# A change to a kernel

A Trainium2 kernel in raw Bass. Each change is traced through the code before it is run; then its result is given, and at the end why.

## The inputs

From the reference program:

~~~python
D_MODEL = 1024
BATCH = 1
SEQ = 512
DEPTH = 1
D_MIX = D_MODEL
ATT_WIDTH = D_MIX // 2
HGRN_WIDTH = D_MIX - ATT_WIDTH
ATT_HEADS = 4
ATT_VDIM = ATT_WIDTH // ATT_HEADS
ATT_QKDIM = ATT_VDIM // 2
HGRN_HEADS = 4
HGRN_VDIM = HGRN_WIDTH // HGRN_HEADS
HGRN_EXPAND = 128
HGRN_FDIM = HGRN_HEADS * HGRN_EXPAND
N_GROUPS = 4
EXPERTS_PER_GROUP = 8
TOP_K = 2
D_EXPERT = 512
ROPE_THETA = 10000.0
NORM_EPS = 1e-6
SUBLN_EPS = 1e-5
Q_BLOCK = 128
CHUNK = 64
IN_COLS = 3 * ATT_WIDTH + 3 * HGRN_FDIM + 2 * HGRN_WIDTH
kernel_name = 'hymba_diffattn_hgrn2_hmoe_encoder'
_drawn_inputs = setup_inputs
def setup_inputs(seed: int = 0) -> dict:
    key = jax.random.key(seed)
    ks = jax.random.split(key, 20)
    f32 = jnp.float32
    nrm = lambda k, shp, s: jax.random.normal(k, shp, f32) * s
    L, D, G, E, F = DEPTH, D_MODEL, N_GROUPS, EXPERTS_PER_GROUP, D_EXPERT
    return {
        'x': nrm(ks[0], (BATCH, SEQ, D), 1.0),
        'w_in': nrm(ks[1], (L, D, IN_COLS), D ** -0.5),
        'w_out': nrm(ks[2], (L, D_MIX, D), D_MIX ** -0.5),
        'g_mix': 1.0 + nrm(ks[3], (L, D), 0.02),
        'lam_params': nrm(ks[4], (L, 4, ATT_QKDIM), 0.1),
        'subln_g': 1.0 + nrm(ks[5], (L, ATT_VDIM), 0.02),
        'hgrn_gnorm_g': 1.0 + nrm(ks[6], (L, HGRN_VDIM), 0.02),
        'hgrn_lb': nrm(ks[7], (2, L + 1, HGRN_FDIM), 0.1),
        'g_ffn': 1.0 + nrm(ks[8], (L, D), 0.02),
        'w_gr': nrm(ks[9], (L, D, G), D ** -0.5),
        'b_gr': nrm(ks[10], (L, G), 0.01),
        'w_er': nrm(ks[11], (L, G, D, E), D ** -0.5),
        'b_er': nrm(ks[12], (L, G, E), 0.01),
        'w_gate': nrm(ks[13], (L, G, E, D, F), D ** -0.5),
        'w_up': nrm(ks[14], (L, G, E, D, F), D ** -0.5),
        'w_down': nrm(ks[15], (L, G, E, F, D), F ** -0.5),
        'g_final': 1.0 + nrm(ks[16], (D,), 0.02),
    }
def setup_inputs(seed=0):
    import zlib
    import numpy as np
    out = dict(_drawn_inputs(seed))
    spreads = {}
    factors = {'lam_params': 91.472,
     'subln_g': 8.564,
     'hgrn_gnorm_g': 12.247,
     'hgrn_lb': 6.718,
     'b_gr': 24.059,
     'b_er': 19.931,
     'g_final': 23.401,
     'g_ffn': 5.352}
    for name, (base, spread) in spreads.items():
        noise = np.random.default_rng([zlib.crc32(name.encode()), seed]).standard_normal(out[name].shape)
        drawn = base * np.exp(spread * noise) if base else spread * noise
        out[name] = __import__('jax').numpy.asarray(drawn.astype(out[name].dtype))
    for name, factor in factors.items():
        out[name] = (out[name] * factor).astype(out[name].dtype)
    return out
~~~

## The kernel

This version passes the check below. Parts that the changes do not touch are left out, as marked.

~~~python
from contextlib import ExitStack
import concourse.bass as bass
import numpy as np
from concourse import mybir
ALU = mybir.AluOpType
ACT = mybir.ActivationFunctionType
F32 = mybir.dt.float32
I32 = mybir.dt.int32
X = mybir.AxisListType.X
P = 128
T = 512
D = 1024
NT = T // P
NK = D // P
H = 4
HD = 128
QD = 64
SLICES = 8
NG, NE, NX = 4, 8, 32
F = 512
# ... lines 21 to 30 left out
def small_constants():
# ... lines 32 to 36 left out
    named = {
        "ident": np.eye(P),
# ... lines 39 to 43 left out
        "key4": every(np.arange(NG, 0, -1)),
# ... lines 45 to 51 left out
    at, n = {}, 0
    for name, a in named.items():
        at[name] = (n, a.shape[1])
        n += a.shape[1]
    return np.concatenate([np.asarray(a, np.float32) for a in named.values()], 1), at
# ... lines 57 to 70 left out
def slot_rows():
    token = np.arange(T).reshape(NT, P).T
    rows = np.zeros((P, NT, 2, 4), np.int32)
    rows[..., 0] = token[:, :, None]
    rows[..., 1] = 2 * token[:, :, None] + np.arange(2)
# ... lines 76 to 86 stand in the diff
    scratch_t = nc.dram_tensor("slot_table", [TABW * CAP, 4], I32, kind="Internal").ap()
    scratch_y = nc.dram_tensor("pair_rows", [2 * T, D], F32, kind="Internal").ap()
    w_in = a["w_in"][0].rearrange("(k p) (s h c) -> k p s h c", p=P, s=SLICES, h=H)
    w_out = a["w_out"][0].rearrange("(k p) n -> p k n", p=P)
    w_gate = a["w_gate"][0].rearrange("g e (p k) f -> (g e) p (k f)", p=P)
    w_up = a["w_up"][0].rearrange("g e (p k) f -> (g e) p (k f)", p=P)
    w_down = a["w_down"][0].rearrange("g e (p k) d -> (g e) p (k d)", p=P)
    x_tiles = a["x"][0].rearrange("(j p) d -> p j d", p=P)
    out_tiles = out[0].rearrange("(j p) d -> p j d", p=P)
    ctx = ExitStack()
    with ctx:
        KB = 1024
        base = (nc.sbuf_base + 31) // 32 * 32
        end = nc.sbuf_usable_end - base
        def region(start, stop):
            cursor = [start]
            def place(name, shape, dt=F32):
                size = 4 * int(np.prod(shape))
                at = cursor[0]
                cursor[0] += (size + 31) // 32 * 32
                assert cursor[0] <= stop, (name, cursor[0], stop)
                return nc.alloc_sbuf_tensor_at(name, [P, *shape], dt, offset=base + at)
            return place
        x_sb = region(0, 16 * KB)("x_sb", [NT, D])
        mixer_x = region(0, 16 * KB)
        decay = mixer_x("decay", [2, 8, P])
        ke = mixer_x("ke", [2, 7, P])
        hT = region(16 * KB, 32 * KB)("hT", [NK, T])
        WE = 3 * NK * F
        ring_at = region(32 * KB, 128 * KB)
        ring = [ring_at(f"ring{p}", [WE]) for p in range(2)]
        front0 = region(32 * KB, 80 * KB)
# ... lines 119 to 125 left out
        kend = front0("kend", [2, P])
        state = front0("state", [P])
        front1 = region(80 * KB, 128 * KB)
        w_sb = front1("w_sb", [NK * SLICES * P])
        qk = front1("qk", [NT, 2 * HD])
# ... lines 131 to 136 stand in the diff
        g_ffn = keep("g_ffn_sb", [D])
        g_fin = keep("g_fin_sb", [D])
        cols = keep("cols", [NK + 2])
        lam = keep("lam", [8])
        stat = keep("stat", [64])
        br = keep("br", [NG + NX])
# ... lines 143 to 150 left out
        shared = 128 * KB + sum(
            (4 * n + 31) // 32 * 32 for n in
            (sum(n for _, n in const_at.values()), D, D, NK + 2, 8, 64, NG + NX, TABW * 4, NT * 8, NT * 2,
             MAXB - NX + 1, 2, 2, 2, 8))
        front2 = region(shared, end)
        catT = front2("catT", [2 * H, T])
        qe = front2("qe", [3, 8, P])
        x2_pad = front2("x2_pad", [KB])
        lb1 = x2_pad[:, :].rearrange("p (d n) -> p d n", d=2)
        sg = front2("sg", [NT, 4, P])
        lb = front2("lb", [2, H * HD])
# ... lines 162 to 164 left out
        square = front2("square", [D])
# ... lines 166 to 170 left out
        route_at = region(shared + 32 * KB, end)
        x2 = region(shared + 16 * KB, shared + 32 * KB)("x2", [NT, D])
        moe = region(shared, shared + 32 * KB)
        xg = [moe(f"xg{p}", [D]) for p in range(2)]
        xT = [moe(f"xT{p}", [NK, CAP]) for p in range(2)]
# ... lines 176 to 178 left out
        ysb = [moe(f"ysb{p}", [D]) for p in range(2)]
        wr = region(shared, shared + 16 * KB)
        logit = route_at("logit", [NT, NG + NX])
# ... lines 182 to 189 left out
        ps = ctx.enter_context(nc.psum_tensor("ps", [P, 8, 512], F32))
# ... lines 191 to 193 left out
        ident, before, ones = cc("ident"), cc("before"), cc("ones")
        router = wr("router", [NK, NG + NX])
        def sem(name):
            return ctx.enter_context(nc.semaphore(name))
        const_in = sem("const_in")
        x_in = sem("x_in")
# ... lines 200 to 206 stand in the diff
        slots_out = sem("slots_out")
        tab_in = sem("tab_in")
        gate_in = [sem(f"gate_in{p}") for p in range(2)]
        up_in = [sem(f"up_in{p}") for p in range(2)]
        down_in = [sem(f"down_in{p}") for p in range(2)]
        gathered = [sem(f"gathered{p}") for p in range(2)]
# ... lines 213 to 218 left out
        x_rstd = sem("x_rstd")
# ... lines 220 to 224 left out
        p0_left = sem("p0_left")
        p1_left = sem("p1_left")
        roped = sem("roped")
        gated = sem("gated")
        logged = sem("logged")
        taken = sem("taken")
        turned_ps = sem("turned_ps")
# ... lines 232 to 237 left out
        att_pv = sem("att_pv")
# ... lines 239 to 248 left out
        chunk_ps = sem("chunk_ps")
        chunk_o = sem("chunk_o")
        chunk_s = sem("chunk_s")
        head_sq = sem("head_sq")
        head_rstd = sem("head_rstd")
        head_norm = sem("head_norm")
# ... lines 255 to 260 stand in the diff
        f_normed = sem("f_normed")
        f_turned = sem("f_turned")
        f_turned_sb = sem("f_turned_sb")
        logits_ps = sem("logits_ps")
        route = sem("route")
        route_exp = sem("route_exp")
        ranked = sem("ranked")
        routed = sem("routed")
        idx_ready = sem("idx_ready")
        sidx_ready = sem("sidx_ready")
# ... lines 271 to 275 left out
        hid_done = sem("hid_done")
# ... lines 277 to 286 left out
        block = ctx.enter_context(nc.Block())
        N_CONST = 10
        STEPS = 8
        chunk_of = lambda i: i if i < NT else 2 * NT - 1 - i
        s_before = lambda i: i - (i > NT - 1)
# ... lines 292 to 297 stand in the diff
            for j in range(NT):
                sp.dma_start(x_sb[:, j, :], x_tiles[:, j, :]).then_inc(x_in, 16)
            sp.dma_start(cst[:, :], a["c_small"]).then_inc(const_in, 16)
            sp.dma_start(cols[:, 0:NK], a["g_mix"][0].rearrange("(k p) -> p k", p=P),
                         allow_slow_non_contiguous=True).then_inc(const_in, 16)
            sp.dma_start(cols[:, NK:NK + 1], a["subln_g"][0].rearrange("(p o) -> p o", o=1),
                         allow_slow_non_contiguous=True).then_inc(const_in, 16)
            sp.dma_start(cols[:, NK + 1:NK + 2], a["hgrn_gnorm_g"][0].rearrange("(p o) -> p o", o=1),
                         allow_slow_non_contiguous=True).then_inc(const_in, 16)
            def load_head(h, n):
                for k in range(NK):
                    at = (2 * k + n) * 4 * P
                    sp.dma_start(w_sb[:, at:at + 4 * P].rearrange("p (s c) -> p s c", s=4),
# ... lines 311 to 314 left out
            for d in range(2):
                for r, to in ((0, lb[:, d, :]), (1, lb1[:, d, :])):
                    sp.dma_start(to, a["hgrn_lb"][d, r:r + 1, :].to_broadcast([P, H * HD])).then_inc(const_in, 16)
            sp.dma_start(br[:, 0:NG], a["b_gr"].to_broadcast([P, NG])).then_inc(const_in, 16)
# ... lines 319 to 321 left out
            sp.dma_start(br[:, NG:], a["b_er"].rearrange("l g e -> l (g e)").to_broadcast([P, NX])).then_inc(tables_in, 16)
            sp.dma_start(g_ffn[:, :], a["g_ffn"].to_broadcast([P, D])).then_inc(tables_in, 16)
            sp.dma_start(g_fin[:, :], a["g_final"].rearrange("(o n) -> o n", o=1).to_broadcast([P, D])).then_inc(tables_in, 16)
            sp.dma_start(rows[:, :, :, :].rearrange("p a b c -> p (a b c)"), a["c_rows"]).then_inc(tables_in, 16)
            sp.dma_start(scratch_t, a["c_empty"]).then_inc(table_clear, 16)
            with sp.Fori(1, H) as h:
                for n in range(2):
# ... lines 329 to 339 stand in the diff
            def load_down(p, e):
                sp.dma_start(ring[p][:, 2 * NK * F:], w_down[e]).then_inc(down_in[p], 16)
            load_in(0, 0)
            load_down(0, 0)
            sp.wait_ge(mixed, 2 * NT)
            sp.dma_start(router[:, :, 0:NG], a["w_gr"][0].rearrange("(k p) g -> p k g", p=P)).then_inc(router_in, 16)
            for g in range(NG):
# ... lines 347 to 352 stand in the diff
                sp.dma_start(scratch_h[j * P:(j + 1) * P, :], x2[:, j, :]).then_inc(rows_out, 16)
            sp.wait_ge(slots_out, 2 * NT * 16)
            by_slot = scratch_t.rearrange("(b s) w -> s b w", s=CAP)
            for half in range(2):
                sp.dma_start(tab[half * CAP:(half + 1) * CAP, :, :], by_slot).then_inc(tab_in, 16)
# ... lines 358 to 365 left out
            sp.wait_ge(routed, 1)
# ... lines 367 to 376 left out
            for j in range(NT):
                sp.wait_ge(l_out, j + 1)
                sp.dma_start(out_tiles[:, j, :], x_sb[:, j, :]).then_inc(stored, 16)
            sp.wait_ge(stored, NT * 16)
        @block.gpsimd
        def _(pool):
            def rsqrt(dst, src):
                return pool.tensor_tensor(dst, src, cc("power")[:, 0:dst.shape[-1]], ALU.pow)
            pool.wait_ge(const_in, N_CONST * 16)
            pool.wait_ge(x_sq, NT)
            pool.tensor_scalar(stat[:, 4:8], stat[:, 0:4], 1.0 / D, 1e-6, ALU.mult, ALU.add).then_inc(x_rstd, 1)
# ... lines 388 to 401 stand in the diff
                    kT = turned[:, 3 + d, c * P:(c + 1) * P]
                    pool.wait_ge(decayed, h * STEPS + i + 1)
                    if i >= 2:
                        pool.wait_ge(pairs_ps, h * STEPS + i - 1)
                        pool.wait_ge(kend_ps, h * STEPS + i - 1)
                    pool.tensor_tensor(ke[:, b, :, :], decay[:, b, 1:8, :], kT.unsqueeze(1).to_broadcast([P, 7, P]),
# ... lines 408 to 417 stand in the diff
                pool.tensor_scalar(stat[:, 40 + j:41 + j], stat[:, 36 + j:37 + j], 1.0 / D, 1e-6, ALU.mult, ALU.add).then_inc(f_rstd, 1)
                pool.wait_ge(f_rstd, 2 * j + 1)
                rsqrt(stat[:, 44 + j:45 + j], stat[:, 40 + j:41 + j]).then_inc(f_rstd, 1)
            pool.wait_ge(table_clear, 16)
            pool.wait_ge(routed, 1)
            for j in range(NT):
                for c in range(2):
                    pool.indirect_dma_start(scratch_t, bass.IndirectOffsetOnAxis(ap=pos[:, j, c:c + 1], axis=0),
                                            rows[:, j, c, :], None).then_inc(slots_out, 16)
            pool.wait_ge(tab_in, 32)
# ... lines 428 to 434 stand in the diff
                b = 2 * t + p
                pool.wait_ge(xT_ps, b + 1)
                gather(b + PREF, p)
# ... lines 438 to 444 stand in the diff
                                        ysb[p][0:CAP, :], None, bounds_check=2 * T - 1,
                                        oob_is_err=False).then_inc(scattered[p], 16)
            gather(0, 0)
            gather(1, 1)
            for p in range(2):
# ... lines 450 to 462 left out
            for j in range(NT):
                pool.wait_ge(l_sq, j + 1)
                pool.tensor_scalar(stat[:, 52 + j:53 + j], stat[:, 48 + j:49 + j], 1.0 / D, 1e-6, ALU.mult, ALU.add).then_inc(l_rstd, 1)
                pool.wait_ge(l_rstd, 2 * j + 1)
                rsqrt(stat[:, 56 + j:57 + j], stat[:, 52 + j:53 + j]).then_inc(l_rstd, 1)
        R = {}
        @block.vector
        def _(dve):
# ... lines 471 to 480 left out
            dve.tensor_reduce(lam[:, 0:2], square[:, 256:384].rearrange("p (a c) -> p a c", a=2), X, ALU.add).then_inc(prep, 1)
            dve.tensor_tensor(lb[:, :, :].rearrange("p a b -> p (a b)"), x2_pad[:, :],
                              lb[:, :, :].rearrange("p a b -> p (a b)"), ALU.subtract).then_inc(prep, 1)
            dve.wait_ge(lb_exp, 2)
            dve.tensor_scalar(lb[:, :, :], lb[:, :, :], 1.0, None, ALU.add).then_inc(prep, 1)
# ... lines 486 to 489 left out
            dve.tensor_scalar(lam[:, 4:5], lam[:, 5:6], -LAMBDA_INIT, None, ALU.add).then_inc(prep, 1)
            dve.tensor_scalar(cols[:, NK:NK + 1], cols[:, NK:NK + 1], 1.0 - LAMBDA_INIT, None, ALU.mult).then_inc(prep, 1)
            dve.wait_ge(prep, 8)
            dve.wait_ge(tables_in, 8 * 16)
            def leave_piece(g, q):
                n, j = q // NT, q % NT
                if n == 0:
# ... lines 497 to 502 left out
                    dve.wait_ge(p0_left, g * 2 * NT + 2 * (j + 1))
                    if not isinstance(g, int) and j == 0:
                        dve.wait_ge(turned_ps, g * 5 - 3)
# ... lines 506 to 512 left out
                    dve.tensor_tensor(xo, xo, turn[:, :, :], ALU.add).then_inc(roped, 1)
# ... lines 514 to 516 left out
                dve.wait_ge(p1_left, g * 3 * NT + 3 * (j + 1))
                dve.tensor_scalar(sg[:, j, :, :], sg[:, j, :, :], 1.0, None, ALU.add).then_inc(gated, 1)
                dve.wait_ge(gated, g0 + 1)
                dve.reciprocal(sg[:, j, :, :], sg[:, j, :, :]).then_inc(gated, 1)
                dve.wait_ge(gated, g0 + 2)
                dve.tensor_scalar(kk, kk, -1.0, 1.0, ALU.mult, ALU.add).then_inc(gated, 1)
                dve.tensor_tensor(sg[:, j, 0, :], sg[:, j, 0, :], vq[:, j, P:], ALU.mult).then_inc(gated, 1)
                dve.wait_ge(gated, g0 + 3)
                cols_h = slice(0, P) if isinstance(g, int) else bass.ds(g * P, P)
                dve.tensor_tensor(lbk[:, :, :], lb[:, :, cols_h], kk, ALU.mult).then_inc(gated, 1)
                dve.tensor_tensor(sg[:, j, 3, :], sg[:, j, 3, :], ig[:, j, P:], ALU.mult).then_inc(gated, 1)
                dve.wait_ge(gated, g0 + 5)
                dve.tensor_tensor(kk, kk, lbk[:, :, :], ALU.subtract).then_inc(gated, 1)
            def head(h, ahead):
# ... lines 531 to 536 stand in the diff
                    dve.tensor_reduce(mx, ps[:, 2:4, :], X, ALU.max).then_inc(att_steps, 1)
                    dve.wait_ge(att_steps, n + 1)
                    dve.tensor_scalar(nb(j), mx, -SCALE, None, ALU.mult).then_inc(att_steps, 1)
                    dve.wait_ge(att_exp, h * 2 * NT + 2 * j + 2)
                    dve.reciprocal(rl(j), al(j)).then_inc(att_steps, 1)
# ... lines 542 to 544 left out
                    dve.scalar_tensor_tensor(probs[:, j % 2, 0, :], probs[:, j % 2, 1, :], ratio, probs[:, j % 2, 0, :],
                                             ALU.mult, ALU.add).then_inc(att_steps, 1)
# ... lines 547 to 551 left out
                for i in range(STEPS):
# ... lines 553 to 561 left out
                    dve.tensor_reduce(pairs_sb[:, i % 2, :], picked[:, :, :].rearrange("p l t -> p t l"), X, ALU.add).then_inc(pairs_left, 1)
# ... lines 563 to 570 left out
                dve.tensor_tensor(sq[:, 0:4, :], oa[:, :, :], oa[:, :, :], ALU.mult).then_inc(head_sq, 1)
                dve.tensor_tensor(sq[:, 4:8, :], oh[:, :, :], oh[:, :, :], ALU.mult).then_inc(head_sq, 1)
                dve.wait_ge(head_sq, h * 4 + 2)
                dve.tensor_reduce(stat[:, 12:16], sq[:, 0:4, :], X, ALU.add).then_inc(head_sq, 1)
                dve.tensor_reduce(stat[:, 16:20], sq[:, 4:8, :], X, ALU.add).then_inc(head_sq, 1)
                leave_slot(NT + STEPS - 1)
                dve.wait_ge(head_rstd, h * 3 + 3)
                dve.tensor_tensor(oa[:, :, :], oa[:, :, :], stat[:, 28:32].unsqueeze(2).to_broadcast([P, NT, P]),
                                  ALU.mult).then_inc(head_norm, 1)
                dve.tensor_tensor(oh[:, :, :], oh[:, :, :], stat[:, 32:36].unsqueeze(2).to_broadcast([P, NT, P]),
                                  ALU.mult).then_inc(head_norm, 1)
                dve.wait_ge(taken, h * 3 + 3)
                dve.wait_ge(head_norm, h * 3 + 2)
                dve.tensor_tensor(oh[:, :, :], oh[:, :, :], gate_now[:, :, :], ALU.mult).then_inc(head_norm, 1)
                leave_slot(NT + STEPS)
            def leave_att(h, j):
                if j == 0:
                    dve.wait_ge(head_turned, h * 2)
                dve.wait_ge(att_pv, h * NT + j + 1)
                dve.tensor_scalar(oa[:, j, :], ps[:, 6 + j % 2, 0:P], rl(j)[:, 0:1], None, ALU.mult).then_inc(att_o, 1)
            def scale_q(h, i):
# ... lines 592 to 594 left out
                if i >= 3:
                    dve.wait_ge(chunk_ps, h * STEPS + i - 2)
# ... lines 597 to 601 left out
            def leave_chunk(h, i):
                d, c = i // NT, chunk_of(i)
                dve.wait_ge(chunk_ps, h * STEPS + i + 1)
                if d == 0:
                    dve.tensor_copy(oh[:, c, :], ps[:, 7, 0:P]).then_inc(chunk_o, 1)
                else:
                    dve.wait_ge(chunk_o, h * STEPS + i)
                    dve.tensor_tensor(oh[:, c, :], oh[:, c, :], ps[:, 7, 0:P], ALU.add).then_inc(chunk_o, 1)
# ... lines 610 to 612 left out
                    if i:
                        dve.wait_ge(chunk_s, h * 6 + s_before(i))
                    dve.tensor_copy(state[:, :], ps[:, 7, P:2 * P]).then_inc(chunk_s, 1)
                else:
                    dve.wait_ge(dec_kept, h * STEPS + i + 1)
# ... lines 618 to 639 stand in the diff
                ins.then_inc(route, 1)
                dve.wait_ge(route, count[0])
                if name:
# ... lines 643 to 650 stand in the diff
            gd = r_a[:, 0:NT * NG].rearrange("p (j g) -> p j g", j=NT)
            go = r_b[:, 0:NT * NG].rearrange("p (j g) -> p j g", j=NT)
            gmax, kmax, psum_g, m1, m2 = (rs[:, n:n + NT] for n in (0, 4, 8, 12, 24))
            dlt, x12, pg, w1, w2 = (rs[:, n:n + NT] for n in (16, 20, 28, 32, 36))
            step(dve.tensor_reduce(gmax, lg, X, ALU.max))
            step(dve.tensor_tensor(gd, lg, bt(t4(gmax), NT, NG), ALU.subtract), "gdiff")
# ... lines 657 to 661 left out
            first_of(go, lg, gmax, "key4", NG)
            by_group = slot[:, :, :].rearrange("p j (g e) -> p j g e", g=NG)
            for g in range(NG):
# ... lines 665 to 667 left out
            step(dve.tensor_tensor(es, by_group[:, :, 0, :], by_group[:, :, 1, :], ALU.add))
            step(dve.tensor_tensor(es, es, by_group[:, :, 2, :], ALU.add))
            step(dve.tensor_tensor(es, es, by_group[:, :, 3, :], ALU.add))
# ... lines 671 to 674 left out
            step(dve.scalar_tensor_tensor(es, o1, NEG, es, ALU.mult, ALU.add))
# ... lines 676 to 678 left out
            for c, o in ((0, o1), (1, o2)):
                for g in range(NG):
                    step(dve.tensor_tensor(po[:, c, :, g * NE:(g + 1) * NE], o, bt(go[:, :, g:g + 1], NT, NE), ALU.mult))
            step(dve.tensor_tensor(member[:, :, :], po[:, 0, :, :], po[:, 1, :, :], ALU.add), "member")
            dve.wait_ge(route_exp, 2)
            step(dve.tensor_reduce(psum_g, gd, X, ALU.add))
            step(dve.reciprocal(pg, psum_g))
            step(dve.tensor_scalar(w1, x12, 1.0, None, ALU.add))
# ... lines 687 to 692 left out
            dve.wait_ge(ranked, 1)
# ... lines 694 to 699 left out
            step(dve.tensor_reduce(nx, w7, X, ALU.add))
            ww = wide[:, :].rearrange("p (e j) -> p e j", j=NX)
            step(dve.tensor_tensor(ww, bt(nx.unsqueeze(1), NX, NX), cc("le").rearrange("p (e j) -> p e j", j=NX), ALU.mult))
            step(dve.tensor_reduce(oend, ww, X, ALU.add))
            step(dve.tensor_tensor(jump, oend, nx, ALU.subtract))
            step(dve.scalar_tensor_tensor(jump, jump, float(CAP), cc("jump0"), ALU.mult, ALU.add))
# ... lines 706 to 708 left out
            step(dve.tensor_tensor(slot[:, :, :], slot[:, :, :], bt(cc("base").unsqueeze(1), NT, NX), ALU.add))
            step(dve.tensor_tensor(slot[:, :, :], slot[:, :, :], big, ALU.add))
            for c in range(2):
                step(dve.tensor_tensor(big, po[:, c, :, :], slot[:, :, :], ALU.mult))
                step(dve.tensor_reduce(rs[:, 40 + 4 * c:44 + 4 * c], big, X, ALU.add))
                step(dve.tensor_copy(pos[:, :, c:c + 1].rearrange("p j o -> p (j o)"), rs[:, 40 + 4 * c:44 + 4 * c]))
            nov = MAXB - NX
            wo = wide[:, 0:nov * NX].rearrange("p (j e) -> p j e", e=NX)
            step(dve.tensor_tensor(wo, bt(cc("jj").unsqueeze(2), nov, NX), bt(oend.unsqueeze(1), nov, NX), ALU.is_ge))
            step(dve.tensor_reduce(rs[:, 64:64 + nov], wo, X, ALU.add))
            step(dve.tensor_scalar(rs[:, 64:64 + nov], rs[:, 64:64 + nov], float(NX - 1), None, ALU.min))
            step(dve.tensor_copy(eid[:, 0:nov], rs[:, 64:64 + nov]))
            dve.tensor_copy(eid[:, nov:nov + 1], oend[:, NX - 1:NX]).then_inc(routed, 1)
            dve.wait_ge(tab_in, 32)
            def expert(t, p, first):
# ... lines 724 to 727 left out
                dve.scalar_tensor_tensor(hid[p][CAP:P, :], ps[CAP:P, 2 + p, :], wslot[CAP:P, p, :], sl[p][CAP:P, :],
                                         ALU.mult, ALU.mult).then_inc(hid_done, 1)
# ... lines 730 to 738 left out
            dve.wait_ge(routed, 1)
# ... lines 740 to 744 left out
            for j in range(NT):
                dve.wait_ge(y_in, NT * 16)
                dve.tensor_tensor(x_sb[:, j, :], x_sb[:, j, :], y_pairs[:, j, 0, :], ALU.add).then_inc(summed, 1)
                dve.wait_ge(summed, 2 * j + 1)
                dve.tensor_tensor(x_sb[:, j, :], x_sb[:, j, :], y_pairs[:, j, 1, :], ALU.add).then_inc(summed, 1)
            for j in range(NT):
                dve.wait_ge(l_rstd, 2 * j + 2)
                dve.scalar_tensor_tensor(x_sb[:, j, :], x_sb[:, j, :], stat[:, 56 + j:57 + j], g_fin[:, :],
                                         ALU.mult, ALU.mult).then_inc(l_out, 1)
        @block.scalar
        def _(act):
            for j in range(NT):
# ... lines 757 to 759 left out
                act.activation(catT[:, 0:2, :].rearrange("p a b -> p (a b)"), x_sb[:, j, :], ACT.Square,
                               accum_out=stat[:, j:j + 1]).then_inc(x_sq, 1)
            act.wait_ge(x_rstd, 2)
            for j in range(NT):
                act.activation(x_sb[:, j, :], x_sb[:, j, :], ACT.Copy, scale=stat[:, 8 + j:9 + j]).then_inc(x_normed, 1)
# ... lines 765 to 768 left out
            for k in range(NK):
                act.wait_ge(x_turned, k + 1)
                ins = act.activation(hT[:, k, :], ps[:, k % 2, :], ACT.Copy, scale=cols[:, k:k + 1])
                ins.then_inc(head_done if k == NK - 1 else hT_ready, 1)
            def leave_piece(g, q):
                n, j = q // NT, q % NT
                bank = ps[:, j % 2, :]
                act.wait_ge(projected, g * 2 * NT + q + 1)
                if n == 0:
                    if not isinstance(g, int) and j == 0:
                        act.wait_ge(taken, g * 3 - 2)
                        act.wait_ge(turned_ps, g * 5)
                    act.activation(vq[:, j, :], bank[:, 256:512], ACT.Copy).then_inc(p0_left, 1)
                    act.activation(sg[:, j, 0, :], bank[:, 384:512], ACT.Exp, scale=-1.0).then_inc(p0_left, 1)
                    return
                if not isinstance(g, int) and j == 0:
                    act.wait_ge(taken, g * 3)
                    act.wait_ge(logged, g)
                act.activation(sg[:, j, 1:3, :], bank[:, 0:256], ACT.Exp, scale=-1.0).then_inc(p1_left, 1)
                act.activation(sg[:, j, 3, :], bank[:, 384:512], ACT.Exp, scale=-1.0).then_inc(p1_left, 1)
                act.activation(ig[:, j, :], bank[:, 256:512], ACT.Copy).then_inc(p1_left, 1)
            def head(h, ahead):
                def leave_slot(s):
                    for q in pieces_of[s] if ahead else ():
                        leave_piece(h + 1, q)
                def leave_turn(n):
                    act.wait_ge(turned_ps, h * 5 + n + 1)
                    act.activation(turned[:, n, :], ps[:, 4 + n % 4, :], ACT.Copy).then_inc(turned_sb, 1)
# ... lines 797 to 802 left out
                for j in range(NT):
# ... lines 804 to 815 left out
                    if j >= 2:
                        act.wait_ge(att_pv, h * NT + j - 1)
                    act.activation(probsT[:, j % 2, :], ps[:, 4 + j % 2, :], ACT.Copy).then_inc(probsT_sb, 1)
# ... lines 819 to 828 left out
                for i in range(STEPS):
# ... lines 830 to 832 left out
                    if i >= 2:
                        act.wait_ge(chunk_ps, h * STEPS + i - 1)
                    act.activation(kend[:, i % 2, :], ps[:, 6, 0:P], ACT.Copy).then_inc(kend_left, 1)
# ... lines 836 to 838 left out
                at = (lambda o: slice(h + o, h + o + 1)) if isinstance(h, int) else (lambda o: bass.ds(h + o, 1))
                act.activation(catT[:, at(0), :].rearrange("p a t -> p (a t)"), ps[:, 6, :], ACT.Copy,
                               scale=cols[:, NK:NK + 1]).then_inc(cat_a, 1)
                act.wait_ge(head_turned, h * 2 + 2)
                act.activation(catT[:, at(H), :].rearrange("p a t -> p (a t)"), ps[:, 7, :], ACT.Copy,
                               scale=cols[:, NK + 1:NK + 2]).then_inc(head_done, 1)
            for q in range(2 * NT):
                leave_piece(0, q)
# ... lines 847 to 860 stand in the diff
            act.activation(rs[:, 20:24], rs[:, 16:20], ACT.Exp).then_inc(route_exp, 1)
            def leave_xT(b, p):
                act.wait_ge(xT_ps, b + 1)
                act.activation(xT[p][:, :, :].rearrange("p k s -> p (k s)"), ps[:, p, :], ACT.Copy).then_inc(xT_sb, 1)
            def expert(t, p, first):
# ... lines 866 to 870 left out
                act.activation(hidT[p][:, :, :].rearrange("p k s -> p (k s)"), ps[:, 4 + p, 0:NF * CAP], ACT.Copy).then_inc(hidT_sb, 1)
# ... lines 872 to 874 left out
                act.activation(ysb[p][0:CAP, 0:F], ps[0:CAP, 6 + p, :], ACT.Copy).then_inc(y_lo, 1)
# ... lines 876 to 886 left out
            for j in range(NT):
# ... lines 888 to 890 left out
                act.activation(ring[1][:, 0:D], x_sb[:, j, :], ACT.Square, accum_out=stat[:, 48 + j:49 + j]).then_inc(l_sq, 1)
        @block.tensor
        def _(pe):
            pe.wait_ge(const_in, N_CONST * 16)
            for k in range(NK):
# ... lines 896 to 899 left out
                for j in range(NT):
                    ins = pe.transpose(ps[:, k % 2, j * P:(j + 1) * P], x_sb[:, j, k * P:(k + 1) * P], ident)
                ins.then_inc(x_turned, 1)
            def part(g, u):
                q = u // 2
                n, j = q // NT, q % NT
                if u % 2 == 0:
                    if j == 0:
                        pe.wait_ge(w_landed[n], g * NK * 16 + NK * 16)
                    if n == 0 and j < 2:
                        if not isinstance(g, int):
                            pe.wait_ge(p1_left, g * 3 * NT + 3 * (j - 1))
                    elif n == 0 or j < 2:
                        pe.wait_ge(roped, g * 4 * NT + 4 * (j - 1 + NT * n))
                    else:
                        pe.wait_ge(p1_left, g * 3 * NT + 3 * (j - 1))
                for k in range(u % 2 * NK // 2, (u % 2 + 1) * NK // 2):
                    ins = pe.matmul(ps[:, j % 2, :], hT[:, k, j * P:(j + 1) * P],
# ... lines 918 to 927 stand in the diff
                        ins = pe.transpose(ps[:, 4 + n % 4, j * P:(j + 1) * P], src, ident)
                    ins.then_inc(turned_ps, 1)
                def values(j):
                    pe.wait_ge(probsT_sb, h * NT + j + 1)
                    pe.wait_ge(taken, h * 3 + 1)
# ... lines 933 to 937 left out
                    ins.then_inc(att_pv, 1)
# ... lines 939 to 942 left out
                for j in range(NT):
# ... lines 944 to 950 left out
                    if j == 0:
                        pe.wait_ge(gated, h * 7 * NT + 7 * NT)
# ... lines 953 to 961 left out
                    for c in range(NT):
                        ins = pe.transpose(ps[:, 4 + j % 2, c * P:(c + 1) * P], probs[:, j % 2, 0, c * P:(c + 1) * P], ident)
# ... lines 964 to 977 left out
                def chunk(i):
# ... lines 979 to 981 left out
                    if i == 0:
                        pe.wait_ge(att_o, h * NT + NT)
                        pe.wait_ge(taken, h * 3 + 2)
# ... lines 985 to 993 left out
                    ins.then_inc(chunk_ps, 1)
                decay_sums(0)
                values(NT - 1)
                for i in range(STEPS):
# ... lines 998 to 1018 left out
                    pe.transpose(ps[:, 6, 0:P], ke[:, i % 2, 6, :], ident).then_inc(kend_ps, 1)
# ... lines 1020 to 1023 left out
                for n, src in enumerate((oa, oh)):
                    pe.wait_ge(head_norm, h * 3 + (1 if n == 0 else 3))
                    for j in range(NT):
                        ins = pe.transpose(ps[:, 6 + n, j * P:(j + 1) * P], src[:, j, :], ident)
                    ins.then_inc(head_turned, 1)
            pe.wait_ge(head_done, 1)
            for u in range(4 * NT):
                part(0, u)
            with pe.Fori(0, H - 1) as h:
                head(h, True)
# ... lines 1034 to 1061 stand in the diff
                    ins = pe.matmul(ps[:, 3, j * NX:(j + 1) * NX], before if i == j else ones, member[:, i, :],
# ... lines 1063 to 1069 stand in the diff
                ins.then_inc(xT_ps, 1)
            def expert(t, p, first):
                b = 2 * t + p
                pe.wait_ge(xT_sb, b + 1)
                pe.wait_ge(gate_in[p], 16 * t + 16)
                pe.wait_ge(up_in[p], 16 * t + 16)
                for k in range(NK):
                    for n in range(2):
                        ins = pe.matmul(ps[n * CAP:(n + 1) * CAP, 2 + p, :], xT[p][:, k, :],
# ... lines 1079 to 1085 stand in the diff
                ins.then_inc(hidT_ps, 1)
                pe.wait_ge(hidT_sb, b + 1)
                pe.wait_ge(down_in[p], 16 * t + 16)
                if not first:
                    pe.wait_ge(y_lo, b - 1)
                    pe.wait_ge(y_hi, b - 1)
                for k in range(NF):
                    for n in range(2):
                        at = 2 * NK * F + k * D + n * 512
                        ins = pe.matmul(ps[n * CAP:(n + 1) * CAP, 6 + p, :], hidT[p][:, k, :], ring[p][:, at:at + 512],
# ... lines 1096 to 1103 left out
            pe.wait_ge(routed, 1)
# ... lines 1105 to 1109 left out
_INS = ["x", "w_in", "w_out", "g_mix", "lam_params", "subln_g", "hgrn_gnorm_g", "hgrn_lb", "g_ffn",
        "w_gr", "b_gr", "w_er", "b_er", "w_gate", "w_up", "w_down", "g_final"]
def kernel(**inputs):
# ... lines 1113 to 1122 left out
    out = nc.dram_tensor("out_0", (1, T, D), F32, kind="ExternalOutput").ap()
# ... lines 1124 to 1126 left out
~~~

## The check

Each version is built for the chip and then run in the instruction-level simulator with its race detector on. The run must end, and the outputs must be finite and agree with the reference within bounds. A version can fail by a data race, a semaphore race, a deadlock, NaN or inf, wrong values, a read of memory that it has not written, or a refusal by the build. The simulator fills memory that was never written with NaN and refuses most reads of bytes that still belong to an earlier tile.

## Change 1, to the kernel above

~~~diff
--- before.py
+++ after.py
@@ -76,11 +76,11 @@
     empty = np.zeros((TABW * CAP, 4), np.int32)
     empty[:, 1] = NOPAIR
     return rows.reshape(P, -1), empty
-def wait_apart(eng, held, n, sem, value):
-    if not isinstance(value, int):
-        value = eng.to_reg(value)
+def wait_apart(eng, held, n, *waits):
+    waits = [(sem, v if isinstance(v, int) else eng.to_reg(v)) for sem, v in waits]
     eng.wait_ge(held, n)
-    eng.wait_ge(sem, value)
+    for sem, v in waits:
+        eng.wait_ge(sem, v)
 def encoder_block(nc, a, out):
     const_at = small_constants()[1]
     scratch_h = nc.dram_tensor("normed_rows", [T, D], F32, kind="Internal").ap()
@@ -131,6 +131,7 @@
         vq = front1("vq", [NT, 2 * HD])
         ig = front1("ig", [NT, 2 * HD])
         lng = front1("lng", [NT, 2, P])
+        x_part = region(80 * KB + 4 * NK * SLICES * P, 128 * KB)("x_part", [NT - 1, D])
         y_pairs = region(32 * KB, 64 * KB)("y_pairs", [NT, 2, D])
         keep = region(128 * KB, end)
         cst = keep("cst", [sum(n for _, n in const_at.values())])
@@ -200,7 +201,7 @@
         x_again = sem("x_again")
         tables_in = sem("tables_in")
         w_landed = [sem(f"w_landed{n}") for n in range(2)]
-        wout_in = sem("wout_in")
+        wout_in = [sem(f"wout_in{n}") for n in range(2)]
         router_in = sem("router_in")
         table_clear = sem("table_clear")
         rows_out = sem("rows_out")
@@ -255,6 +256,8 @@
         head_turned = sem("head_turned")
         cat_a = sem("cat_a")
         mixed = sem("mixed")
+        mixed_part = sem("mixed_part")
+        part_added = sem("part_added")
         residual = sem("residual")
         f_sq = sem("f_sq")
         f_rstd = sem("f_rstd")
@@ -292,6 +295,12 @@
         LAST = (NT - 1, 2 * NT - 1)
         PARTS = (2, 2, 2, 2, 1, 1, 1, 1, 1, 1, 1, 1, 0)
         parts_of = [range(sum(PARTS[:s]), sum(PARTS[:s + 1])) for s in range(len(PARTS))]
+        LAST_PARTS = (0, 2, 2, 2, 1, 1, 1, 1, 1, 1, 1, 1, 2)
+        last_parts_of = [range(sum(LAST_PARTS[:s]), sum(LAST_PARTS[:s + 1])) for s in range(len(PARTS))]
+        last_pieces_of = [[u // 2 for u in r if u % 2] for r in last_parts_of]
+        EARLY = [k for k in range(2 * H) if k % H < H - 1]
+        LATE = [k for k in range(2 * H) if k % H == H - 1]
+        part_x = lambda j: x_part[:, j, :] if j < NT - 1 else x2_pad[:, :]
         pieces_of = [[u // 2 for u in r if u % 2] for r in parts_of]
         @block.sync
         def _(sp):
@@ -329,11 +338,14 @@
                     sp.wait_ge(projected, h * 8 - 4 + 4 * n)
                     load_head(h, n)
             sp.wait_ge(projected, H * 8)
-            sp.dma_start(w_sb[:, :].rearrange("p (k n) -> p k n", k=NK), w_out).then_inc(wout_in, 16)
+            for k in EARLY + LATE:
+                sp.dma_start(w_sb[:, k * D:(k + 1) * D], w_out[:, k, :]).then_inc(wout_in[k in LATE], 16)
+            sp.wait_ge(turned_ps, 5 * H - 3)
+            sp.wait_ge(taken, 3 * H)
+            for j in range(NT):
+                sp.dma_start(part_x(j), x_tiles[:, j, :]).then_inc(x_again, 16)
             sp.wait_ge(head_done, H + 1)
             sp.wait_ge(cat_a, H)
-            for j in range(NT):
-                sp.dma_start(x_sb[:, j, :], x_tiles[:, j, :]).then_inc(x_again, 16)
             def load_in(p, e):
                 sp.dma_start(ring[p][:, 0:NK * F], w_gate[e]).then_inc(gate_in[p], 16)
                 sp.dma_start(ring[p][:, NK * F:2 * NK * F], w_up[e]).then_inc(up_in[p], 16)
@@ -347,6 +359,7 @@
                 sp.dma_start(router[:, :, NG + g * NE:NG + (g + 1) * NE],
                              a["w_er"][0, g].rearrange("(k p) e -> p k e", p=P)).then_inc(router_in, 16)
             load_in(1, 1)
+            sp.wait_ge(residual, NT)
             load_down(1, 1)
             for j in range(NT):
                 sp.wait_ge(f_normed, j + 1)
@@ -388,14 +401,11 @@
             pool.wait_ge(x_rstd, 1)
             rsqrt(stat[:, 8:12], stat[:, 4:8]).then_inc(x_rstd, 1)
             with pool.Fori(0, H) as h:
-                pool.wait_ge(att_pv, h * NT)
-                pool.wait_ge(p0_left, h * 2 * NT + 2 * NT)
+                wait_apart(pool, x_rstd, 2, (att_pv, h * NT), (p0_left, h * 2 * NT + 2 * NT))
                 pool.tensor_copy(va_now[:, :, :], vq[:, :, 0:P]).then_inc(taken, 1)
-                pool.wait_ge(chunk_ps, h * STEPS)
-                pool.wait_ge(p1_left, h * 3 * NT + 3 * NT)
+                wait_apart(pool, x_rstd, 2, (chunk_ps, h * STEPS), (p1_left, h * 3 * NT + 3 * NT))
                 pool.tensor_copy(hi_now[:, :, :], ig[:, :, 0:P]).then_inc(taken, 1)
-                pool.wait_ge(head_norm, h * 3)
-                pool.wait_ge(gated, h * 7 * NT + 7 * NT)
+                wait_apart(pool, x_rstd, 2, (head_norm, h * 3), (gated, h * 7 * NT + 7 * NT))
                 pool.tensor_copy(gate_now[:, :, :], sg[:, :, 3, :]).then_inc(taken, 1)
                 for i in range(STEPS):
                     d, c, b = i // NT, chunk_of(i), i % 2
@@ -408,10 +418,10 @@
                                        ALU.mult).then_inc(k_scaled, 1)
                     last = P - 1 if d == 0 else 0
                     pool.tensor_copy(dec[:, i:i + 1], decay[:, b, 0, last:last + 1]).then_inc(dec_kept, 1)
-                wait_apart(pool, x_rstd, 2, head_sq, h * 4 + 4)
+                wait_apart(pool, x_rstd, 2, (head_sq, h * 4 + 4))
                 pool.tensor_scalar(stat[:, 20:24], stat[:, 12:16], 1.0 / HD, 1e-5, ALU.mult, ALU.add).then_inc(head_rstd, 1)
                 pool.tensor_scalar(stat[:, 24:28], stat[:, 16:20], 1.0 / HD, 1e-6, ALU.mult, ALU.add).then_inc(head_rstd, 1)
-                wait_apart(pool, x_rstd, 2, head_rstd, h * 3 + 2)
+                wait_apart(pool, x_rstd, 2, (head_rstd, h * 3 + 2))
                 rsqrt(stat[:, 28:36], stat[:, 20:28]).then_inc(head_rstd, 1)
             for j in range(NT):
                 pool.wait_ge(f_sq, j + 1)
@@ -428,7 +438,7 @@
             pool.wait_ge(rows_out, NT * 16)
             def gather(b, p):
                 pool.tensor_copy(idx_g[0:CAP, p, :], tab[0:CAP, b, 0:1]).then_inc(idx_ready, 1)
-                wait_apart(pool, routed, 1, idx_ready, b + 1)
+                wait_apart(pool, routed, 1, (idx_ready, b + 1))
                 pool.indirect_dma_start(xg[p][0:CAP, :], None, scratch_h,
                                         bass.IndirectOffsetOnAxis(ap=idx_g[0:CAP, p, :], axis=0)).then_inc(gathered[p], 16)
             def scatter(t, p, first):
@@ -438,7 +448,7 @@
                 if not first:
                     pool.wait_ge(scattered[p], 16 * t)
                 pool.tensor_copy(idx_s[0:CAP, p, :], tab[0:CAP, b, 1:2]).then_inc(sidx_ready, 1)
-                wait_apart(pool, routed, 1, sidx_ready, b + 1)
+                wait_apart(pool, routed, 1, (sidx_ready, b + 1))
                 pool.wait_ge(y_lo, b + 1)
                 pool.wait_ge(y_hi, b + 1)
                 pool.indirect_dma_start(scratch_y, bass.IndirectOffsetOnAxis(ap=idx_s[0:CAP, p, :], axis=0),
@@ -531,6 +541,11 @@
                 def leave_slot(s):
                     for q in pieces_of[s] if ahead else ():
                         leave_piece(h + 1, q)
+                    for q in () if ahead else last_pieces_of[s]:
+                        xs = part_x(q // 2)[:, q % 2 * 512:(q % 2 + 1) * 512]
+                        dve.wait_ge(x_again, NT * 16)
+                        dve.wait_ge(mixed_part, q + 1)
+                        dve.tensor_tensor(xs, xs, ps[:, q % 2, :], ALU.add).then_inc(part_added, 1)
                 for j in range(NT):
                     n = h * 5 * NT + 5 * j
                     dve.wait_ge(scored, h * NT + j + 1)
@@ -618,22 +633,24 @@
                     dve.wait_ge(chunk_s, h * 6 + s_before(i))
                     dve.scalar_tensor_tensor(state[:, :], state[:, :], dec[:, i:i + 1], ps[:, 7, P:2 * P],
                                              ALU.mult, ALU.add).then_inc(chunk_s, 1)
+            def norm_rows(j):
+                dve.wait_ge(residual, j + 1)
+                dve.wait_ge(f_rstd, 2 * j + 2)
+                dve.scalar_tensor_tensor(x2[:, j, :], x_sb[:, j, :], stat[:, 44 + j:45 + j], g_ffn[:, :],
+                                         ALU.mult, ALU.mult).then_inc(f_normed, 1)
             for q in range(2 * NT):
                 leave_piece(0, q)
             with dve.Fori(0, H - 1) as h:
                 head(h, True)
             head(H - 1, False)
             for j in range(NT):
-                for n in range(2):
-                    dve.wait_ge(x_again, NT * 16)
-                    dve.wait_ge(mixed, 2 * j + n + 1)
-                    xs = x_sb[:, j, n * 512:(n + 1) * 512]
-                    dve.tensor_tensor(xs, xs, ps[:, 2 * j + n, :], ALU.add).then_inc(residual, 1)
-            for j in range(NT):
-                dve.wait_ge(residual, 2 * j + 2)
-                dve.wait_ge(f_rstd, 2 * j + 2)
-                dve.scalar_tensor_tensor(x2[:, j, :], x_sb[:, j, :], stat[:, 44 + j:45 + j], g_ffn[:, :],
-                                         ALU.mult, ALU.mult).then_inc(f_normed, 1)
+                dve.wait_ge(part_added, 2 * NT)
+                dve.wait_ge(mixed, 2 * j + 2)
+                dve.tensor_tensor(x_sb[:, j, :], part_x(j), ps[:, 2 * j:2 * j + 2, :].rearrange("p a b -> p (a b)"),
+                                  ALU.add).then_inc(residual, 1)
+                if j:
+                    norm_rows(j - 1)
+            norm_rows(NT - 1)
             count = [0]
             def step(ins, name=None):
                 count[0] += 1
@@ -643,8 +660,8 @@
                     assert R.setdefault(name, count[0]) == count[0], (name, count[0])
             bt = lambda ap, *s: ap.to_broadcast([P, *s])
             t4 = lambda ap: ap.unsqueeze(2)
-            dve.wait_ge(logits_ps, 1)
-            step(dve.tensor_tensor(logit[:, :, :], ps[:, 2, 0:NT * (NG + NX)].rearrange("p (j n) -> p j n", j=NT),
+            dve.wait_ge(logits_ps, NT)
+            step(dve.tensor_tensor(logit[:, :, :], ps[:, 0:2 * NT:2, 0:NG + NX],
                                    bt(br[:, :].unsqueeze(1), NT, NG + NX), ALU.add))
             lg = logit[:, :, 0:NG]
             le_ = logit[:, :, NG:]
@@ -847,14 +864,19 @@
             with act.Fori(0, H - 1) as h:
                 head(h, True)
             head(H - 1, False)
-            for j in range(NT):
-                act.wait_ge(residual, 2 * j + 2)
+            def leave_normed(j):
+                for n in range(2):
+                    act.wait_ge(f_turned, 2 * j + n + 1)
+                    act.activation(hT[:, 4 * n:4 * n + 4, j * P:(j + 1) * P],
+                                   ps[:, 2 * j + n, :].rearrange("p (k t) -> p k t", k=4), ACT.Copy).then_inc(f_turned_sb, 1)
+            for j in range(NT):
+                act.wait_ge(residual, j + 1)
                 if j:
                     act.wait_ge(f_sq, j)
                 act.activation(square[:, :], x_sb[:, j, :], ACT.Square, accum_out=stat[:, 36 + j:37 + j]).then_inc(f_sq, 1)
-            for k in range(NK):
-                act.wait_ge(f_turned, k + 1)
-                act.activation(hT[:, k, :], ps[:, k % 2, :], ACT.Copy).then_inc(f_turned_sb, 1)
+                if j:
+                    leave_normed(j - 1)
+            leave_normed(NT - 1)
             act.wait_ge(route, R["gdiff"])
             act.activation(r_a[:, 0:NT * NG], r_a[:, 0:NT * NG], ACT.Exp).then_inc(route_exp, 1)
             act.wait_ge(route, R["ediff"])
@@ -918,10 +940,27 @@
                                     w_sb[:, (2 * k + n) * 512:(2 * k + n + 1) * 512], start=k == 0, stop=k == NK - 1)
                 if u % 2:
                     ins.then_inc(projected, 1)
+            def mix(q, bank, chunks, start, stop):
+                for k in chunks:
+                    at = k * D + q % 2 * 512
+                    ins = pe.matmul(ps[:, bank, :], catT[:, k, q // 2 * P:(q // 2 + 1) * P], w_sb[:, at:at + 512],
+                                    start=start and k == chunks[0], stop=stop and k == chunks[-1])
+                return ins
             def head(h, ahead):
                 def parts(s):
                     for u in parts_of[s] if ahead else ():
                         part(h + 1, u)
+                    for u in () if ahead else last_parts_of[s]:
+                        q = u // 2
+                        if u == 0:
+                            pe.wait_ge(wout_in[0], len(EARLY) * 16)
+                            pe.wait_ge(p1_left, H * 3 * NT)
+                            pe.wait_ge(cat_a, H - 1)
+                        if u % 2 == 0 and q >= 2:
+                            pe.wait_ge(part_added, q - 1)
+                        ins = mix(q, q % 2, EARLY[u % 2 * 3:u % 2 * 3 + 3], u % 2 == 0, u % 2 == 1)
+                        if u % 2:
+                            ins.then_inc(mixed_part, 1)
                 def turned_back(n):
                     for j in range(NT):
                         src = qk[:, j, n * P:(n + 1) * P] if n < 2 else sg[:, j, n - 2, :]
@@ -1034,28 +1073,28 @@
             head(H - 1, False)
             pe.wait_ge(head_done, H + 1)
             pe.wait_ge(cat_a, H)
-            pe.wait_ge(wout_in, 16)
-            wo = w_sb[:, :].rearrange("p (k n) -> p k n", k=NK)
-            for j in range(NT):
+            pe.wait_ge(wout_in[1], len(LATE) * 16)
+            pe.wait_ge(part_added, 2 * NT)
+            for q in range(2 * NT):
+                mix(q, q, LATE, True, True).then_inc(mixed, 1)
+            def logits(j):
+                pe.wait_ge(f_turned_sb, 2 * j + 2)
+                for k in range(NK):
+                    ins = pe.matmul(ps[:, 2 * j, 0:NG + NX], hT[:, k, j * P:(j + 1) * P],
+                                    router[:, k, :], start=k == 0, stop=k == NK - 1)
+                ins.then_inc(logits_ps, 1)
+            for j in range(NT):
+                pe.wait_ge(f_normed, j + 1)
                 for n in range(2):
-                    for k in range(NK):
-                        ins = pe.matmul(ps[:, 2 * j + n, :], catT[:, k, j * P:(j + 1) * P], wo[:, k, n * 512:(n + 1) * 512],
-                                        start=k == 0, stop=k == NK - 1)
-                    ins.then_inc(mixed, 1)
-            pe.wait_ge(f_normed, NT)
-            for k in range(NK):
-                if k >= 2:
-                    pe.wait_ge(f_turned_sb, k - 1)
-                for j in range(NT):
-                    ins = pe.transpose(ps[:, k % 2, j * P:(j + 1) * P], x2[:, j, k * P:(k + 1) * P], ident)
-                ins.then_inc(f_turned, 1)
-            pe.wait_ge(f_turned_sb, NK)
-            pe.wait_ge(router_in, (1 + NG) * 16)
-            for j in range(NT):
-                for k in range(NK):
-                    ins = pe.matmul(ps[:, 2, j * (NG + NX):(j + 1) * (NG + NX)], hT[:, k, j * P:(j + 1) * P],
-                                    router[:, k, :], start=k == 0, stop=k == NK - 1)
-            ins.then_inc(logits_ps, 1)
+                    for k in range(4):
+                        at = (4 * n + k) * P
+                        ins = pe.transpose(ps[:, 2 * j + n, k * P:(k + 1) * P], x2[:, j, at:at + P], ident)
+                    ins.then_inc(f_turned, 1)
+                if j == 1:
+                    pe.wait_ge(router_in, (1 + NG) * 16)
+                if j:
+                    logits(j - 1)
+            logits(NT - 1)
             pe.wait_ge(route, R["member"])
             for j in range(NT + 1):
                 for i in range(min(j + 1, NT)):
@@ -1063,7 +1102,7 @@
                                     start=i == 0, stop=i == min(j, NT - 1))
             ins.then_inc(ranked, 1)
             def turn_rows(b, p, t):
-                wait_apart(pe, ranked, 1, gathered[p], 16 * t + 16)
+                wait_apart(pe, ranked, 1, (gathered[p], 16 * t + 16))
                 for k in range(NK):
                     ins = pe.transpose(ps[:, p, k * CAP:(k + 1) * CAP],
                                        xg[p][0:CAP, :].rearrange("s (f k) -> s k f", k=NK)[:, k, :], ident[0:CAP, 0:CAP])
@@ -1079,7 +1118,7 @@
                                         ring[p][:, (n * NK + k) * F:(n * NK + k + 1) * F], start=k == 0, stop=k == NK - 1)
                 ins.then_inc(gate_up, 1)
                 turn_rows(b + 1, 1 - p, t + p)
-                wait_apart(pe, ranked, 1, hid_done, b + 1)
+                wait_apart(pe, ranked, 1, (hid_done, b + 1))
                 for k in range(NF):
                     ins = pe.transpose(ps[:, 4 + p, k * CAP:(k + 1) * CAP],
                                        hid[p][CAP:P, :].rearrange("s (f k) -> s k f", k=NF)[:, k, :], ident[CAP:P, CAP:P])
~~~

### Trace

**Step 1, the hunks in order.**
- `wait_apart` takes several (sem, value) pairs. Every register is built before the first wait.
- `x_part` is a new [3,1024] buffer at 80 KB + 32 KB.
- `wout_in` becomes two semaphores; `mixed_part` and `part_added` are new.
- New tables: `LAST_PARTS`, `EARLY`, `LATE`, `part_x`.
- SP loads w_out by chunk, loads x into `part_x` earlier, and puts `load_down(1,1)` behind `residual`.
- Pool only uses the new `wait_apart`.
- DVE adds partial sums in the last head, then adds residuals two banks at a time and interleaves `norm_rows`. Logits are read from banks 0, 2, 4, 6.
- ACT gets `leave_normed`.
- PE gets `mix`, last-head parts in banks 0/1, late chunks in banks 0..7, and per-token-tile transposes and logits.

**Step 2, slot tables.** `LAST_PARTS` sums to 0+2+2+2+8+2 = 16, so u runs 0..15.
- u0,1 fall in slot 1, u2,3 in 2, u4,5 in 3, u6..13 in slots 4..11, u14,15 in 12.
- DVE pieces: q0 in slot 1, q1 in 2, q2 in 3, q3 in 5, q4 in 7, q5 in 9, q6 in 11, q7 in 12.
- EARLY = [0,1,2,4,5,6] and LATE = [3,7]. `wout_in[k in LATE]` selects index 0 or 1, giving totals 96 and 32, which match `len(EARLY) * 16` and `len(LATE) * 16`.

**Step 3, bytes of `x_part`.** w_sb takes 8192·4 = 32 KB, 80..112 KB. Then qk 112..116, vq 116..120, ig 120..124, lng 124..128. `x_part` is 112..124 KB, over qk, vq and ig. Can the DMA overwrite live data?
- It waits `turned_ps` 5H-3 = 17 = 15+2, so the last head's qk has been transposed twice; `src = qk[...] if n < 2` makes those two all the transposes of qk.
- It waits `taken` 3H = 12. The last increment sits behind `gated` 7·NT·H, and so behind DVE's reads of `vq[:, j, P:]` and `ig[:, j, P:]`. The first two increments cover the `0:P` halves.
- No projection follows in the last head to refill them. All readers are ordered.

**Step 4, row 3.** `x2_pad` follows catT (16 KB) and qe (12 KB), so it is at shared+28..32 KB, exactly `x2[:, 3, :]`. Its earlier use is the bounds preparation through `lb1`, long finished. `norm_rows(3)` writes it after `residual` 4, which completes the read of `part_x(3)`. Rows 0..2 of x2 cover qe; they are written after `mixed` 4 or more, which PE raises after the last chunk.

**Step 5, w_sb refill.** SP waits `projected` 32, so every matmul on the old weights is done. The eight pieces of 1024 floats fill 8192 exactly. Row chunk k is catT chunk k: attention head h is k=h, the other is k=4+h. Head 3 is thus 3 and 7, the LATE set.

**Step 6, catT in the early parts.** PE waits `cat_a` 3, which covers chunks 0..2. What covers chunk 6, written with `head_done` 4? `turned_back` in head 3 writes banks 6 and 7 for n=2,3, the banks ACT copied from for chunks 2 and 6, so a wait is needed before it, and its line is not printed. Also, ACT's `turned_sb` copies of head 3 come after the chunk 6 copy. ACT's queue is strict FIFO (the Trainium skill's PSUM page), and head 3's scores before slot 1 need those copies. The scores' wait lines are left out; nothing printed contradicts the order.

**Step 7, banks 0/1 in the last head.** `pe.wait_ge(p1_left, H * 3 * NT)` is 48, all of ACT's reads. DVE's rope reads were covered when part n=1, j=1 waited `roped` g·16+16. Scores and decay sums use 2:4, others 4..7. Parts q≥2 wait `part_added` q-1, so piece q-2 of the same bank has been read. Accumulation of q=3 spans slots 4 and 5 in bank 1; the q=2 group is complete and in bank 0, and the head's other work is in banks 2..7, so no start flag clears it.

**Step 8, deadlock in the slots.** q2 at PE slot 3 waits for DVE slot 1; q3 at slot 4 waits for q1, DVE slot 2; q6 at slot 10 waits for q4, DVE slot 7; q7 at slot 12 waits `part_added` 6, DVE slot 9. DVE slot 1 waits `x_again` 64, which depends on `taken` 12 and `turned_ps` 17. Pool's three copies for head 3 need only head 2 results and `gated`, raised during head 2. No cycle. PE's call of `parts(12)` lies in lines left out; DVE's printed `leave_slot(NT + STEPS)` and the 13-entry table are consistent with one.

**Step 9, late mixes.** PE waits `head_done` 5, `cat_a` 4, `wout_in[1]` 32 and `part_added` 8, then writes bank q with chunks [3,7], start and stop true. The old code wrote these eight banks behind the first two waits; the new `part_added` wait protects 0/1. DVE waits `mixed` 2j+2 and reads banks 2j,2j+1 as [P,1024], with the other input in SBUF: one PSUM input, legal. Results go to x_sb over decay and ke; their Pool and PE readers precede `head_rstd` 12, `head_norm`, `head_turned` and `mixed`. The removed DMA to x_sb had that same chain up to `head_turned`.

**Step 10, normalisation loop.** DVE order: residual 0, residual 1, norm 0, residual 2, norm 1, residual 3, norm 2, norm 3. norm 0 waits `f_rstd` 2, from Pool after ACT's square 0, which needs `residual` 1. ACT order: square 0, square 1, leave 0, and leave 0 needs norm 0, which needs only square 0. No loop forms.

**Step 11, transposes and logits.** For j, PE writes banks 2j,2j+1 after `f_normed` j+1, hence after the residual read. ACT copies [P,4,128] to hT, raising `f_turned_sb` to 2j+2. `logits(j)` waits for that, then starts in bank 2j. `router_in` 80 is waited at j=1 before `logits(0)`. The router DMA overwrites catT only after `mixed` 8. `logits_ps` reaches 4. `ps[:, 0:2 * NT:2, 0:NG + NX]` is [P,4,36], matching logit; the steps stay in the free dimensions. Later PE writes to banks 0,2,4,6 come after `route` has reached "member".

**Step 12, ring[1].** Gate and up fill 80..112 KB after `mixed` 8, with w_sb dead. Down fills 112..128 KB, over `x_part`; `sp.wait_ge(residual, NT)` is 4, the new total, so every read has completed. That wait needs nothing later on SP.

**Step 13, `wait_apart`.** All callers pass tuples, including `turn_rows` and the experts. Pool builds eight loop registers instead of two; the Trainium skill does not say how many are available. The x_rstd wait at 2 is already met by then.

**Step 14, weighing.** No printed line yields a fault. The riskiest new access is x loaded over qk/vq/ig while head 3 runs, closed by `sp.wait_ge(taken, 3 * H)` with `turned_ps` 17. Remaining doubt lies in the unprinted head-start wait for catT chunk 6, the call of slot 12, and register supply. The forecast is a pass.

Verdict before the run: it passes the check (chance of passing: 82 in 100).

### Result

The version passed the check.

## Why change 1 passed

A near version failed with a semaphore race:

~~~text
SemaphoreRace: PE (I-3099) waits for semaphore $106 wout_in >= 96, which can be met by SP (I-259) (incremented it to 16), SP (I-260) (incremented it to 32), SP (I-261) (incremented it to 48), SP (I-262) (incremented it to 64), SP (I-263) (incremented it to 80), SP (I-264) (incremented it to 96) and also by SP (I-261) (incremented it to 48), SP (I-262) (incremented it to 64), SP (I-263) (incremented it to 80), SP (I-264) (incremented it to 96), SP (I-265) (incremented it to 112), SP (I-266) (incremented it to 128): on hardware the wait may pass after either.
~~~

From that version to this one:

~~~diff
--- before.py
+++ after.py
@@ -202,5 +202,5 @@
         tables_in = sem("tables_in")
         w_landed = [sem(f"w_landed{n}") for n in range(2)]
-        wout_in = sem("wout_in")
+        wout_in = [sem(f"wout_in{n}") for n in range(2)]
         router_in = sem("router_in")
         table_clear = sem("table_clear")
@@ -340,5 +340,5 @@
             sp.wait_ge(projected, H * 8)
             for k in EARLY + LATE:
-                sp.dma_start(w_sb[:, k * D:(k + 1) * D], w_out[:, k, :]).then_inc(wout_in, 16)
+                sp.dma_start(w_sb[:, k * D:(k + 1) * D], w_out[:, k, :]).then_inc(wout_in[k in LATE], 16)
             sp.wait_ge(turned_ps, 5 * H - 3)
             sp.wait_ge(taken, 3 * H)
@@ -360,4 +360,5 @@
                              a["w_er"][0, g].rearrange("(k p) e -> p k e", p=P)).then_inc(router_in, 16)
             load_in(1, 1)
+            sp.wait_ge(residual, NT)
             load_down(1, 1)
             for j in range(NT):
@@ -953,5 +954,5 @@
                         q = u // 2
                         if u == 0:
-                            pe.wait_ge(wout_in, len(EARLY) * 16)
+                            pe.wait_ge(wout_in[0], len(EARLY) * 16)
                             pe.wait_ge(p1_left, H * 3 * NT)
                             pe.wait_ge(cat_a, H - 1)
@@ -1073,5 +1074,5 @@
             pe.wait_ge(head_done, H + 1)
             pe.wait_ge(cat_a, H)
-            pe.wait_ge(wout_in, 2 * H * 16)
+            pe.wait_ge(wout_in[1], len(LATE) * 16)
             pe.wait_ge(part_added, 2 * NT)
             for q in range(2 * NT):
~~~

The tightest place is PE's first use of `w_out`. Eight loads are issued with no wait between them, and PE starts on the six `EARLY` chunks while the two `LATE` ones may still be in flight.

In the near version all eight raised one `wout_in`, to 128 in total, and PE waited for 96. The message says that wait can be met by SP (I-259) to (I-264), or with increments of (I-261) to (I-266). The last two can fill the count while an `EARLY` chunk has not landed.

The rule comes from the message and the Trainium skill's DMA page: loads in flight complete in no fixed order, and a partial count shared between them does not say which data landed. The page's remedy is one semaphore per in-flight slot. Here each group needs only its own full total.

This version has `.then_inc(wout_in[k in LATE], 16)`. Six increments go to `wout_in[0]`, waited at `len(EARLY) * 16` = 96; two go to `wout_in[1]`, waited at `len(LATE) * 16` = 32. Each wait needs every increment its semaphore ever gets, so completion order does not matter. The kernel before the change had one load and `pe.wait_ge(wout_in, 16)`, safe for the same reason. The diff from the near version also adds `sp.wait_ge(residual, NT)` before `load_down(1, 1)`; it keeps the down weights off `x_part` until DVE's last read, and the message does not concern it.

The trace in hindsight. Step 2 decided it with "totals 96 and 32, which match", but it counted only. It did not say why the eight unordered loads have two semaphores here, where PE starts on six of them, and step 14 ranked the x load as riskiest instead.

Step 13 is false in "already met by then": the `rsqrt` that raises `x_rstd` to 2 is issued directly before the loop, and no printed Pool line waits for 2 earlier, so the first such wait may stall; harmless.

Steps 6 and 8 rested on left-out lines: the wait behind catT chunk 6 and the call of slot 12. The pass shows that the build had enough registers, that no wait hung, and that the simulator found no race on chunk 6. It settles nothing further about the chip.

To carry over. When one load is split into several in flight and a consumer starts on a subset, check that each waited value equals the sum of all increments its semaphore can have received by then, leaving out those ordered after the increments it counts; otherwise give each subset its own semaphore.
